# A change to a kernel

A Trainium2 kernel in raw Bass. Each change is traced through the code before it is run; then its result is given, and at the end why.

## The inputs

From the reference program:

~~~python
D_MODEL = 1024
BATCH = 1
SEQ = 512
DEPTH = 2
N_MIXERS = 2
POOL_WINDOWS = (2, 4, 8, 16)
N_POOL_GROUPS = len(POOL_WINDOWS)
POOL_GROUP_DIM = D_MODEL // N_POOL_GROUPS
HEAD_DIM = 64
N_HEADS = D_MODEL // HEAD_DIM
DIL_CONFIGS = ((128, 1), (512, 4), (2048, 16))
N_DIL_GROUPS = len(DIL_CONFIGS)
ATTN_WIDTH = N_HEADS * HEAD_DIM
QKV_WIDTH = N_DIL_GROUPS * 3 * ATTN_WIDTH
D_FF = 2816
MACARON_WEIGHT = 0.5
ALPHA = (2.0 * DEPTH) ** 0.25
BETA = (8.0 * DEPTH) ** -0.25
LN_EPS = 1e-5
MASK_VALUE = -1e30
RET_HEADS = 4
RET_DK = 64
RET_DV = 128
RET_CHUNK = 128
RET_THETA = 10000.0
DSA_HEADS = 8
DSA_KV_HEADS = 2
DSA_DH = 64
DSA_ROT = DSA_DH // 4
ROPE_THETA = 500000.0
IDX_HEADS = 4
IDX_DH = 64
IDX_ROT = IDX_DH // 4
TOPK_MAX = 256
Q_BLOCK = 128
GLA_HEADS = 4
GLA_DK = 64
GLA_DV = 128
GLA_RANK = 16
GLA_TAU = 16.0
GLA_CHUNK = 64
N_BRANCH = 3
RMS_EPS = 1e-6
RET_W = RET_HEADS * RET_DV
DSA_W = DSA_HEADS * DSA_DH
GLA_W = GLA_HEADS * GLA_DV
_drawn_inputs = setup_inputs
def setup_inputs(seed=0):
    out = dict(first_inputs(seed))
    for name, value in second_inputs(seed + 1).items():
        if name != "x":
            out[name + "_2"] = value
    return out
def setup_inputs(seed=0):
    import zlib
    import numpy as np
    out = dict(_drawn_inputs(seed))
    spreads = {}
    factors = {'pre_norm_2': 5.792,
     'post_norm_2': 8.0,
     'gla_w_lr_2': 8.0,
     'gla_b_lr_2': 49.888,
     'w_br_dsa_2': 4.236}
    for name, (base, spread) in spreads.items():
        noise = np.random.default_rng([zlib.crc32(name.encode()), seed]).standard_normal(out[name].shape)
        drawn = base * np.exp(spread * noise) if base else spread * noise
        out[name] = jnp.asarray(drawn.astype(out[name].dtype))
    for name, factor in factors.items():
        out[name] = (out[name] * factor).astype(out[name].dtype)
    return out
~~~

## The kernel

This version passes the check below. Parts that the changes do not touch are left out, as marked.

~~~python
from contextlib import ExitStack, contextmanager
import numpy as np
import concourse.bass as bass
from concourse import mybir
from concourse.alu_op_type import AluOpType as ALU
ACT = mybir.ActivationFunctionType
AX = mybir.AxisListType
F32 = mybir.dt.float32
F32R = mybir.dt.float32r
I32 = mybir.dt.int32
U8 = mybir.dt.uint8
P = 128
T = 512
LINE = 1024
TT = T // P
D = 1024
KT = D // P
# ... lines 18 to 21 left out
ADA_GROUP = DEPTH * 3 * D // (FT // 2 + 1)
# ... lines 23 to 26 left out
PAD = 8
# ... lines 28 to 38 left out
RET_Q, RET_K, RET_V, RET_G = 0, 256, 512, 1024
# ... lines 40 to 44 left out
def constants():
# ... lines 46 to 48 left out
    c["identity"] = np.eye(P, dtype=f32)
# ... lines 50 to 59 left out
    d1 = np.where(pd <= 64, 4.0 * pd, BIG).astype(f32)
    d2 = np.where(pd % 4 == 0, 4.0 * pd, BIG).astype(f32)
    c["dist12"] = np.concatenate([d1, d2], axis=1)
    n = 3 * HEADS
    slopes = (2.0 ** (-8.0 * np.arange(1, n + 1) / n)).astype(f32).reshape(3, HEADS)
    c["slopes"] = (slopes.reshape(3, QUADS, 4).transpose(1, 0, 2)).reshape(1, n).astype(f32)
    for name, rot, theta in (("ret", 64, 10000.0), ("dsa", 16, 500000.0)):
# ... lines 67 to 80 stand in the diff
    c["decay"] = np.concatenate(decay, axis=1).astype(f32)
    c["causal"] = np.where(p[None, :] > p[:, None], f32(-BIG), f32(0)).astype(f32)
    masks = []
    for l in range(7):
        b = p >> l
        masks.append((b[None, :] % 2 == 1) & (b[:, None] == b[None, :] - 1))
# ... lines 87 to 92 left out
        self.sem, self.made, self.rolled = sem, 0, None
    def now(self):
        return self.made if self.rolled is None else self.rolled + self.made
    def up(self, ins):
        ins.then_inc(self.sem, 1)
        self.made += 1
        return self.now()
@contextmanager
def rolled(eng, count, raised):
    with eng.Fori(0, count) as i:
        before = {}
        for s, per in raised.items():
# ... lines 105 to 107 left out
    for s, per in raised.items():
# ... lines 109 to 113 left out
FFN = dict(gate_act=FT, hid=FT, hid_hi=FT, hid_lo=FT, z_ready=KT + 2)
HALF = T // 2
WHOLE = KT - 2
TAIL = KT + 2
NORM = dict(zsum_ready=1, mean_ready=1, shifted=KT, tail_mm=2, sq_ready=TAIL, sums_ready=2, off_ready=2, off_squared=2, var_part=2, var_ready=2,
# ... lines 119 to 121 left out
POOLED = dict(u_ready=KT, mixed=KT, mixed_hi=KT, mixed_lo=KT, y_full=KT, y_hi=KT, y_lo=KT, z_ready=KT + 2)
QUAD_PAIRS = 2 * 4
ATTN_PAIRS = QUADS * QUAD_PAIRS
ATTN = dict(scored=ATTN_PAIRS, near_done=ATTN_PAIRS, sc_ready=3 * ATTN_PAIRS, nbias=2 * ATTN_PAIRS, probs=2 * ATTN_PAIRS, normed=2 * ATTN_PAIRS,
            t_done=3 * ATTN_PAIRS, pt_copied=3 * ATTN_PAIRS, pv_done=ATTN_PAIRS, lin_ev=18 * QUADS,
            qk_low=4 * QUADS, o_hi=2 * QUADS, o_lo=2 * QUADS, z_ready=KT + 2)
MIXER_ORDER = ("idx_q", "idx_k", "ret_q", "ret_k", "ret_v0", "ret_v1", "ret_g0", "ret_g1",
               "dsa_q0", "dsa_q1", "dsa_kv", "dsa_g0", "dsa_g1", "gla_k", "gla_q", "lr", "mix_ret",
               "gla_v0", "gla_v1", "gla_g0", "gla_g1", "mix_dsa", "mix_gla", "out")
FILL = MIXER_ORDER[2:22]
INDEX_PAIRS = 3 * 2
DSA_PAIRS = 4 * 4
SINGLE = (DSA_PAIRS - 2, DSA_PAIRS)
RET_STEPS = 2 * 4
ROPES = 3 + 4 + 5
# ... lines 137 to 143 stand in the diff
             lr_mm=2, la_parts=2, la_ready=2, ex_ready=2 * LEVELS * 2, qk_ready=2 * LEVELS * 2,
             lvl_mm=2 * 2 * 10, lvl_cp=2 * 2 * 8, la_next=2 * (LEVELS - 1), so_cp=8,
             e_sq=2 * KT, e_var=2, e_root=2, e_std=2, e_scaled=2 * KT, xh_ready=3 * KT, acts=3 * KT,
             tail_mm=2, o_ev=4, o_sq=TAIL, o_add=WHOLE - 2, o_sum=1, o_var=2, o_root=2, o_std=2, o_scaled=2 * KT, x_out=2 * KT)
class Stage:
    def __init__(self, kind, index, per, base, chunk0):
        self.kind, self.index, self.per, self.base, self.chunk0 = kind, index, per, base, chunk0
        self.index_in_kind = 0
    def at(self, name, n):
        return self.base.get(name, 0) + n
def add(*parts):
    out = {}
    for part in parts:
        for k, v in part.items():
            out[k] = out.get(k, 0) + v
    return out
PRIMED = dict(acc=4, w_lo=8, gate_act=2, hid=2, hid_lo=2, z_ready=4)
SIGNALS = ("acc w_hi w_lo gate_act hid hid_hi hid_lo z_ready zsum_ready mean_ready shifted tail_mm sums_ready off_ready off_squared var_ready logs centred sq_ready "
           "var_part std_ready t_ready x_ready xh_ready acts dve_step act_step "
           "u_ready y_mm mixed mixed_hi mixed_lo y_full y_hi y_lo "
           "scored near_done qk_low sc_ready nbias probs t_done pt_copied pv_done normed lin_ev o_hi o_lo "
           "rot rope_done angles waves idx_mm idx_relu idx_acc kd_ready ikd_ready br_full br_hi br_lo "
           "ret_mm st_ready head_done hsq hvar hstd lr_mm la_parts la_ready ex_ready qk_ready lvl_mm lvl_cp "
           "e_sq e_var e_root e_std e_scaled o_ev o_sq o_add o_sum o_var o_root o_std o_scaled x_out ada_mul ada_mm ada_out mod_ready la_next so_cp ga_ready dv_turned dv_ready dsa_out g_done og_done").split()
class Kernel:
    def __init__(self, nc, dram, stages, ctx):
        self.nc, self.dram, self.ctx = nc, dram, ctx
        self.plan(stages)
        sb = self.sb
# ... lines 173 to 184 left out
        self.freq = sb("freq", [P, 2])
# ... lines 186 to 197 left out
        self.ps = ctx.enter_context(nc.psum_tensor("ps", [P, 8, T], F32))
        sem = lambda n: ctx.enter_context(nc.semaphore(n))
        self.s = {n: Signal(sem(n)) for n in SIGNALS}
        for n, v in PRIMED.items():
            self.s[n].made = v
        self.landed = [[sem(f"landed_{slot}_{part}") for part in ("first", "second")] for slot in ("even", "odd")]
        self.x_in = [sem(f"x_in_{pair}") for pair in range(KT // 2)]
        self.consts_in = sem("consts_in")
        self.out_done = sem("out_done")
# ... lines 207 to 212 stand in the diff
    def sb(self, name, shape, dt=F32, ctx=None):
        return (ctx or self.ctx).enter_context(self.nc.sbuf_tensor(name, shape, dt))
    def plan(self, stages):
        self.stages, self.segments, chunk = [], [], 0
        base = dict(PRIMED)
        for kind, index in stages:
            per, segs = self.describe(kind)(index)
            self.stages.append(Stage(kind, index, per, dict(base), chunk))
            self.stages[-1].index_in_kind = sum(o.kind == kind for o in self.stages) - 1
# ... lines 222 to 225 left out
            for k, v in per.items():
                base[k] = base.get(k, 0) + v
        self.end = base
        self.chunks = chunk
    def describe(self, kind):
        return dict(start=self.stage_start, ffn=self.stage_ffn, pool=self.stage_pool, attn=self.stage_attn,
# ... lines 232 to 246 left out
        out, at = [], 0
# ... lines 248 to 257 left out
    def each_chunk(self, eng, raised, body):
        for c0, count, loads in self.segments:
# ... lines 260 to 262 left out
            else:
                n = len(loads)
                with rolled(eng, count, {self.s[k]: n * per for k, per in raised.items()}) as i:
                    for q, load in enumerate(loads):
                        body(c0 + q + i * n, (c0 + q) // 2 + i * (n // 2), (c0 + q) % 2, load, i)
    def sp_weights(self, sp):
        def load(c, turn, slot, parts, i):
            sp.wait_ge(self.s["w_lo"].sem, 4 * c + 4)
            at = 0
            for half, part in enumerate(parts):
                k, width = part[2], part[4]
                if len(part) == 6:
                    dst = self.w_raw[:, slot, 0:k * P].rearrange("p (k n) -> p k n", k=k)[:, :, part[5]:part[5] + width]
                else:
                    dst = self.w_raw[:, slot, at:at + k * width].rearrange("p (k n) -> p k n", k=k)
                sp.dma_start(dst, self.part_source(part, i)).then_inc(self.landed[slot][half], 16)
                at += k * width
        self.each_chunk(sp, {}, load)
    def pool_weights(self, pool):
        s = self.s
        pool.wait_ge(self.setup, 1)
        def split(c, turn, slot, parts, i):
            n = sum(part[2] * part[4] for part in parts)
            raw, hi, lo = (b[:, slot, 0:n] for b in (self.w_raw, self.wh, self.wl))
            first = 0 if len(parts[0]) == 6 else parts[0][2] * parts[0][4]
            pool.wait_ge(self.landed[slot][0], turn * 16 + 16)
# ... lines 289 to 291 left out
            def high(q):
                if (q + 1) * n // 4 > first >= q * n // 4:
                    pool.wait_ge(self.landed[slot][1], turn * 16 + 16)
# ... lines 295 to 303 left out
        self.each_chunk(pool, dict(w_hi=4, w_lo=4), split)
# ... lines 305 to 314 left out
    def product(self, pe, slot, k, width, c0, out, xs, start=True, stop=True, before=None, count=True, t0=0, order=None):
        xh, xl = xs
        order = order or range(k)
        for t in order:
# ... lines 319 to 321 left out
            for q, (a, b) in enumerate(((self.wh, xh), (self.wh, xl), (self.wl, xh))):
                mm = self.nc.tensor.matmul(out, a[:, slot, w], b(t), start=start and t == order[0] and q == 0,
# ... lines 324 to 327 left out
    def x_tile(self, pe, st, later=0):
# ... lines 329 to 331 left out
    def stage_start(self, index):
        return dict(xh_ready=2 * KT, acts=KT), []
# ... lines 334 to 346 left out
    def act_start(self, act, st):
        act.sem_inc(self.s["gate_act"].sem, PRIMED["gate_act"])
        src = self.dram["x_t"].rearrange("(k p) t -> p k t", p=P)
        for pair in range(KT // 2):
            tiles = slice(2 * pair, 2 * pair + 2)
            act.dma_start(self.x[:, tiles], src[:, tiles]).then_inc(self.x_in[pair], 16)
        consts = self.consts()
        def load(first, last):
            for dst, src in consts[first:last]:
                act.dma_start(dst, src).then_inc(self.consts_in, 16)
# ... lines 357 to 404 left out
    def half(ap, h, residue=False):
# ... lines 406 to 426 left out
    def pe_half_sums(self, pe, st, h, parts=(0, 1, 2)):
# ... lines 428 to 446 left out
    def pe_first(self, pe, st, residue=False):
        s, c = self.s, st.chunk0
        before = self.stages[self.stages.index(st) - 1]
# ... lines 450 to 474 left out
    def pe_last(self, pe, st, chunks, xs, residue=False, sums=None):
        s = self.s
        xh, xl = xs
        at = 0
# ... lines 479 to 503 left out
    def dve_norm_sums(self, dve, st, ev, out_done, residue=False):
# ... lines 505 to 515 left out
        def sums(n, src, m):
# ... lines 517 to 519 left out
            ins = nc.vector.tensor_tensor(out, src[:, 0] if m == 1 else out, src[:, m], ALU.add)
# ... lines 521 to 561 left out
    def act_norm(self, act, st):
        nc, s = self.nc, self.s
        u, eps = self.ln_of(st.kind, st.index)
        def square(m, h=None):
            if h is None:
# ... lines 567 to 570 left out
                out, src = self.squares[:, m], self.x[:, m]
            else:
                act.wait_ge(s["z_ready"].sem, st.at("z_ready", WHOLE + 2 * h + m + 1))
                out, src = self.tail_square(m, h), self.half(self.x[:, WHOLE + m], h)
            s["sq_ready"].up(nc.scalar.activation(out, src, ACT.Square))
# ... lines 576 to 603 left out
        def first(turn):
            for m in range(KT):
# ... lines 606 to 611 left out
                if m >= 5:
                    turn(m - 5)
# ... lines 614 to 720 left out
    def pe_entry(self, pe, st):
        s, c = self.s, st.chunk0
        before = self.stages[self.stages.index(st) - 1]
        for h in range(2):
# ... lines 725 to 732 left out
            if h == 0:
                pe.wait_ge(s["lin_ev"].sem, st.at("lin_ev", 0))
# ... lines 735 to 784 left out
    def pe_exit_sums(self, pe, st, h, parts=(0, 1, 2)):
# ... lines 786 to 796 left out
    def act_exit(self, act, st):
# ... lines 798 to 811 left out
        for m in range(WHOLE):
            act.wait_ge(s["acc"].sem, self.acc(self.chunk_of(st, "out", m // 2), m % 2))
            t = s["lin_ev"].up(nc.scalar.activation(self.mx_o[:, m], self.ps[:, m % 2], ACT.Copy, scale=0.5))
            act.wait_ge(s["lin_ev"].sem, t)
# ... lines 816 to 881 left out
    def stage_ffn(self, n):
        i, half = divmod(n, 2)
# ... lines 884 to 891 left out
        norm = dict(NORM)
# ... lines 893 to 904 left out
        s, c0, ps = self.s, st.chunk0, self.ps
# ... lines 906 to 944 left out
    def act_ffn(self, act, st):
# ... lines 946 to 963 left out
        if self.mixes and not self.splits(st.kind, st.index):
            self.act_positions(act, st)
            for table in (1, 0):
                self.act_waves(act, st, table)
        self.act_norm(act, st)
    def dve_ffn(self, dve, st):
# ... lines 970 to 987 left out
        if self.mixes and not self.splits(st.kind, st.index):
            for table in (1, 0):
                self.dve_angles(dve, st, table)
# ... lines 991 to 1009 left out
    def pe_out(self, pe, st, c1, xs, before=None, residue=False, begun=0):
# ... lines 1011 to 1040 left out
        s, ps = self.s, self.ps
# ... lines 1042 to 1060 left out
        nc, s, ps = self.nc, self.s, self.ps
# ... lines 1062 to 1093 left out
    def dve_pool(self, dve, st):
        nc, s, ps = self.nc, self.s, self.ps
# ... lines 1096 to 1099 left out
        def windows(j):
            g = POOL_ORDER[j]
            src, w, a, b = self.padded[:, j % 2], T + 2 * PAD, self.win_a, self.win_b
            dve.wait_ge(s["u_ready"].sem, st.at("u_ready", 2 * j + 2))
            for level in range(g + 1):
# ... lines 1105 to 1107 left out
                self.dve_then(dve, nc.vector.tensor_tensor(a[:, :, lo:hi], src[:, :, lo - back:hi - back],
                                                           src[:, :, lo + ahead:hi + ahead], ALU.add))
                src, a, b = a, b, a
            for e, at in enumerate((PAD, T)):
                edge = src[:, :, at:at + PAD]
                self.dve_then(dve, nc.vector.tensor_tensor(edge, edge, self.edges[:, g, e].unsqueeze(1).to_broadcast([P, 2, PAD]), ALU.mult))
            for m in range(2):
                u = ps[:, 2 * j + m]
                s["mixed"].up(nc.vector.scalar_tensor_tensor(u, src[:, m, PAD:PAD + T], 0.5 ** (g + 1), u, ALU.mult, ALU.subtract))
# ... lines 1117 to 1139 left out
    Q_SCALE = -E ** -0.5
# ... lines 1141 to 1144 left out
    def memory_attn(self, own):
        sb = self.sb
# ... lines 1147 to 1153 left out
        for name in ("at_oh", "at_ol"):
            base = self.nc.sbuf_base
            assert base % LINE == 0
            sb(name + "_arena", [P, KT * T], F32, own)
            heads = self.nc.alloc_sbuf_tensor_at(name, [P, KT, T], F32R, offset=base)
            self.at_v_odd.append(self.nc.alloc_sbuf_tensor_at(name + "_v", [P, 2, 256], F32, offset=base + (KT - 1) * T * 4))
# ... lines 1160 to 1179 left out
    def pe_attn_scores(self, pe, st, i):
        nc, s, ps = self.nc, self.s, self.ps
        quad, tile, r = self.attn_pair(i)
        own = slice(r * P, (r + 1) * P)
        pe.wait_ge(s["lin_ev"].sem, st.at("lin_ev", 2 * self.tile_chunk(i // 4) + 6))
# ... lines 1185 to 1203 left out
        nc, s, ps = self.nc, self.s, self.ps
# ... lines 1205 to 1225 left out
    def pe_attn_out(self, pe, st, i):
        nc, s, ps = self.nc, self.s, self.ps
        quad, tile, r = self.attn_pair(i)
        if i % 4 == 0:
            pe.wait_ge(s["lin_ev"].sem, st.at("lin_ev", 2 * self.tile_chunk(i // 4 + 1)))
# ... lines 1231 to 1291 left out
    def pe_attn_half(self, pe, st, tile, j, m):
# ... lines 1293 to 1295 left out
        pe.wait_ge(s["lin_ev"].sem, st.at("lin_ev", n - 3 if (tile, j) == (0, 2) else n - 1))
# ... lines 1297 to 1320 left out
    def pe_attn_project(self, pe, st, tile, first=0):
# ... lines 1322 to 1324 left out
    def pe_attn_begin_out(self, pe, st):
        s, c = self.s, st.chunk0 + 9 * QUADS
        arrive = self.arrival(pe, c, KT)
        for m, ks in ((0, range(6)), (1, range(6)), (0, (6,)), (1, (6,))):
            pe.wait_ge(s["lin_ev"].sem, st.at("lin_ev", 18 * QUADS - 1 + m))
# ... lines 1330 to 1377 left out
        self.pe_out(pe, st, c1, self.heads_out(), before=lambda t: pe.wait_ge(s["o_lo"].sem, st.at("o_lo", t + 1)), residue=True, begun=KT - 1)
    def act_attn_half(self, act, st, tile, j, m):
        s = self.s
        c, at = self.tile_chunk(tile) + j, tile % 2
        src = self.ps[:, self.attn_bank(tile, j, m)]
        act.wait_ge(s["acc"].sem, self.acc(st.chunk0 + c, m))
        scale = 1.0
        if j < 3:
            dst = self.at_qk0[:, m, at] if j == 0 else (self.at_q, self.at_k)[m][:, j - 1, at]
            scale = 1.0 if m else self.Q_SCALE
        elif j == 3:
            dst, src = self.at_v[:, 0:2, 2 * m:2 * m + 2, at * P:(at + 1) * P], src.rearrange("q (r g n) -> q g r n", r=2, g=2)
        else:
            dst, src = self.third_values(tile // 2, m), src.rearrange("q (r n) -> q r n", r=2)
        s["lin_ev"].up(self.nc.scalar.activation(dst, src, ACT.Copy, scale=scale))
# ... lines 1393 to 1423 left out
    def dve_attn_qk_low(self, dve, st, tile, parts=(0, 1)):
        s = self.s
        for m in parts:
            dve.wait_ge(s["lin_ev"].sem, st.at("lin_ev", 2 * self.tile_chunk(tile) + m + 1))
# ... lines 1428 to 1436 left out
        nc, s, ps = self.nc, self.s, self.ps
# ... lines 1438 to 1463 left out
        def ev(m):
            dve.wait_ge(s["acc"].sem, self.acc(c1 + m // 2, m % 2))
            self.wait_complete(dve, st, m)
            x = self.by_residue(self.x[:, m])
            s["z_ready"].up(nc.vector.scalar_tensor_tensor(x, x, ALPHA, ps[:, m % 4].rearrange("q (r p) -> q r p", r=4), ALU.mult, ALU.add))
        self.dve_norm_sums(dve, st, ev, lambda m: self.acc(c1 + 3, m), True)
# ... lines 1470 to 1476 stand in the diff
    def tables_at(self, st):
        n = sum(self.tables_of(o) for o in self.stages[:self.stages.index(st) + 1])
        return 16 * n
    def with_ada(self, st):
        return self.mixes and st.index == 0
    def act_ada(self, act, j, pieces):
        w = self.dram["ada_w_2"].rearrange("(k p) n -> p k n", p=P)
        for q in pieces:
            if q >= 2 or not isinstance(j, int):
                act.wait_ge(self.s["ada_mul"].sem, KT * j + 2 * (q - 1))
            src = w[:, 2 * q:2 * q + 2, bass.ds(ADA_GROUP * j, ADA_GROUP)]
            act.dma_start(self.ada_raw[q % 2][:], src).then_inc(self.ada_in[q % 2], 16)
# ... lines 1489 to 1520 left out
    def stage_mixer(self, n):
        d = self.dram
        w = d["w_in_2"][n]
        col = dict(idx_q=IDX_Q, dsa_q0=DSA_Q, dsa_q1=DSA_Q + 256, dsa_kv=DSA_KV, dsa_g0=DSA_G, dsa_g1=DSA_G + 256,
                   ret_q=RET_Q, ret_k=RET_K, ret_v0=RET_V, ret_v1=RET_V + 256, ret_g0=RET_G, ret_g1=RET_G + 256,
                   gla_q=GLA_Q, gla_k=GLA_K, gla_v0=GLA_V, gla_v1=GLA_V + 256, gla_g0=GLA_G, gla_g1=GLA_G + 256)
        branch = dict(mix_ret=d["w_br_ret_2"][n], mix_dsa=d["w_br_dsa_2"][n], mix_gla=d["w_br_gla_2"][n])
# ... lines 1528 to 1537 left out
            elif name == "mix_gla":
                gates = [self.halves(w, 0, KT, (merge[name] + 256 * mp, 0), 256) for mp in range(4)]
                both = [self.halves(branch[name], 0, 4, (512 * half, 0), 512) for half in range(2)]
                loads += [gates[0], gates[1], both[0], gates[2], gates[3], both[1]]
            elif name != "lr":
                loads += [((w, 0, KT, (merge[name] + P * m, 0), P), (branch[name], 0, 4, (P * m, 0), P)) for m in range(KT)]
        return MIXER, [(1, loads)]
# ... lines 1545 to 1551 stand in the diff
        self.causal = sb("causal", [P, P], F32, own)
        self.lr_w = sb("lr_w", [16, 256], F32, own)
        self.iw = sb("iw", [P, 4, 4], F32, own)
        self.top8 = sb("top8", [P, 8], F32, own)
        self.d_nb, self.d_den, self.d_rd = (sb(n, [P, 2, 2], F32, own) for n in ("d_nb", "d_den", "d_rd"))
        assert self.nc.sbuf_base >= self.after_hidden
        self.rope_t = sb("rope_t", [P, 2, 2, T], F32, own)
        def at(name, slot, shape, dt=F32):
            return self.nc.alloc_sbuf_tensor_at(name, shape, dt, offset=base + slot * T * 4)
        self.mx_h = at("mx_h", 16, [P, KT, T])
        self.score = at("score", 0, [P, 3 * T])
        self.iq, self.ik = at("iq", 3, [P, 2, T]), at("ik", 5, [P, T])
# ... lines 1564 to 1569 stand in the diff
        self.gk, self.gq, self.gv, self.gg = at("gk", 7, [P, 2, T]), at("gq", 26, [P, 2, T]), at("gv", 3, [P, 4, T]), at("gg", 28, [P, 4, T])
        self.gf, self.gr, self.gx = at("gf", 42, [P, T]), at("gr", 9, [P, T]), at("gx", 32, [P, 2, T])
        self.sd, self.so = at("sd", 10, [P, 2, T]), at("so", 0, [P, 2, 6 * P])
        self.br_h, self.br_l = at("br_h", 34, [P, 4, T], F32R), at("br_l", 38, [P, 4, T], F32R)
        self.mx_y, self.mx_sg, self.mx_o = at("mx_y", 16, [P, KT, T]), at("mx_sg", 24, [P, 4, T]), at("mx_o", 0, [P, KT, T])
        self.ga, self.la_part, self.z1 = self.stats[0:16, 0], self.stats[:, 0], self.stats[:, 1]
    def lin(self, name):
# ... lines 1577 to 1583 left out
    def chunk_of(self, st, name, at=0):
        return st.chunk0 + self.mixer_chunk[name] + at
    def wait_bank(self, pe, st, n):
        pe.wait_ge(self.s["lin_ev"].sem, st.at("lin_ev", max(n - 1, 0)))
# ... lines 1588 to 1590 left out
    def piece(self, slot, stride, c0, out, xs, ks, first=True, last=True):
        xh, xl = xs
        for t in ks:
            w = slice(t * stride + c0, t * stride + c0 + P)
            for q, (a, b) in enumerate(((self.wh, xh), (self.wh, xl), (self.wl, xh))):
                mm = self.nc.tensor.matmul(out, a[:, slot, w], b(t), start=first and t == ks[0] and q == 0,
# ... lines 1597 to 1609 left out
    def pe_project_pieces(self, pe, st, name, at=0, before=None):
# ... lines 1611 to 1635 left out
    def pe_low_rank(self, pe, st):
        s = self.s
        pe.wait_ge(self.lr_in, 16 * (st.index_in_kind + 1))
        pe.wait_ge(s["ga_ready"].sem, st.at("ga_ready", 1))
# ... lines 1640 to 1661 left out
    def pe_project(self, pe, st, name, mp=0, at=0, before=None, halves=(0, 1), between=None):
        c = self.chunk_of(st, name, at)
        self.wait_chunk(pe, c)
        for m in halves:
            self.wait_bank(pe, st, self.lin(name) + 2 * mp + m)
            self.product(pe, c % 2, KT, P if name == "idx_k" else 256, m * P, self.ps[:, m], self.x_parts(), before=before if m == 0 else None)
# ... lines 1668 to 1673 stand in the diff
                    yield
                    yield
                    self.act_gate(act, st, name, n)
                    yield
            elif name == "lr":
                self.act_low_rank(act, st)
# ... lines 1680 to 1687 stand in the diff
        b, what, q = name[:3], name[4], (2 if name[-1] == "1" else 0) + m
        func, scale = ACT.Copy, 1.0
        if what == "v" and name != "dsa_kv":
            cols = 256 * (q // 2)
            dst = (self.rv if b == "ret" else self.gv)[:, 2 * m:2 * m + 2, cols:cols + 256]
            ps = ps.rearrange("p (r w) -> p r w", r=2)
        elif name in ("gla_g0", "gla_g1"):
            act.wait_ge(s["mixed"].sem, st.at("mixed", 8))
            act.wait_ge(s["g_done"].sem, st.at("g_done", max(q - 1, 0)))
            dst, func, scale = self.mx_sg[:, m], ACT.Tanh, 0.5
        elif what == "g":
            dst, func = (self.rg if b == "ret" else self.dg)[:, q], ACT.Silu
        elif name == "dsa_kv":
            dst = (self.dk, self.dvt)[m][:]
        elif b == "dsa":
            dst, scale = self.dq[:, q], self.Q_SCALE
        elif b == "idx":
            dst = self.iq[:, m]
        else:
# ... lines 1707 to 1709 left out
            dst = dict(ret_q=self.rq, ret_k=self.rk, gla_q=self.gq, gla_k=self.gk)[name][:, m]
        s["lin_ev"].up(self.nc.scalar.activation(dst, ps, func, scale=scale))
    def act_low_rank(self, act, st):
        s = self.s
        for tt in range(2):
            act.wait_ge(s["lr_mm"].sem, st.at("lr_mm", tt + 1))
            s["lin_ev"].up(self.nc.scalar.activation((self.gf[:], self.z1)[tt], self.ps[:, tt], ACT.Identity,
                                                     bias=self.lr_b[:, st.index, tt:tt + 1]))
        act.wait_ge(s["lin_ev"].sem, st.at("lin_ev", self.lin("lr") + 1))
# ... lines 1719 to 1724 left out
    def act_gate(self, act, st, name, n):
# ... lines 1726 to 1731 left out
        s["lin_ev"].up(self.nc.scalar.activation(self.mx_sg[:, n % 2], self.ps[:, n % 2], ACT.Tanh, scale=0.5))
# ... lines 1733 to 1752 left out
    def dve_silu(self, dve, st, q):
        s, m = self.s, q % 2
        dve.wait_ge(s["lin_ev"].sem, st.at("lin_ev", self.lin("gla_g0") + q + 1))
        s["g_done"].up(self.nc.vector.scalar_tensor_tensor(self.gg[:, q], self.mx_sg[:, m], 1.0, self.ps[:, m], ALU.add, ALU.mult))
    def dve_mix_tile(self, dve, st, name, n):
        nc, s, b = self.nc, self.s, self.MIX_ORDER.index(name)
        dve.wait_ge(s["acc"].sem, self.acc(self.chunk_of(st, name, n), 1))
        dve.wait_ge(s["lin_ev"].sem, st.at("lin_ev", self.lin(name) + n + 1))
# ... lines 1761 to 1766 left out
    ROPE_ORDER = ("iq0", "iq1", "ik", "rq0", "rq1", "rk0", "rk1", "dq0", "dq1", "dq2", "dq3", "dk")
    def rope_tile(self, name):
        where = dict(iq=(self.iq, 1, "idx_q"), dq=(self.dq, 1, "dsa_q0"), rq=(self.rq, 0, "ret_q"), rk=(self.rk, 0, "ret_k"))
        if name == "ik":
            return self.ik[:], 1, self.lin("idx_k")
        if name == "dk":
# ... lines 1773 to 1795 stand in the diff
        dve.wait_ge(s["rope_done"].sem, t)
    def dve_angles(self, dve, st, table):
        nc, s = self.nc, self.s
        v = nc.vector
        dve.wait_ge(self.tables_in, self.tables_at(st))
        ang, n = self.sg[:, 1], self.sq[:, 0]
        self.dve_then(dve, v.tensor_copy(n, self.sg[:, 0].bitcast(I32)))
        self.dve_then(dve, v.tensor_scalar(ang, n, self.freq[:, table:table + 1], None, ALU.mult))
        out = self.rope_t[:, table, 1]
        src = ang
        for parts in ((TWO_PI_A, TWO_PI_B, TWO_PI_C), (TWO_PI_A, TWO_PI_B + TWO_PI_C)):
            self.dve_then(dve, v.tensor_scalar(n, src, 1 / (2 * np.pi), ROUND, ALU.mult, ALU.add))
            self.dve_then(dve, v.tensor_scalar(n, n, -ROUND, None, ALU.add))
            for part in parts:
                self.dve_then(dve, v.scalar_tensor_tensor(out, n, -part, src, ALU.mult, ALU.add))
                src = out
        s["angles"].up(v.tensor_scalar(out, out, PI_SAFE, -PI_SAFE, ALU.min, ALU.max))
    def act_positions(self, act, st):
        d = self.dram
        act.wait_ge(self.s["hid"].sem, st.at("hid", FT))
        for dst, src in ((self.sg[:, 0].bitcast(I32), d["positions_2"].to_broadcast([P, T])), (self.freq[:, 0:1], d["const_freq_ret"]),
                         (self.freq[:, 1:2], d["const_freq_dsa"])):
            act.dma_start(dst, src).then_inc(self.tables_in, 16)
    def act_waves(self, act, st, table):
        nc = self.nc
        act.wait_ge(self.s["angles"].sem, 2 - table)
        cos, ang = self.rope_t[:, table, 0], self.rope_t[:, table, 1]
# ... lines 1823 to 1826 left out
    def pe_index_pair(self, pe, st, u):
# ... lines 1828 to 1835 left out
        s["idx_mm"].up(mm)
    def act_index_pair(self, act, st, u):
        s, width = self.s, (u // 2 + 2) * P
        act.wait_ge(s["idx_mm"].sem, st.at("idx_mm", u + 1))
        both = self.ps[:, 6:8, 0:width]
        s["idx_relu"].up(self.nc.scalar.activation(both, both, ACT.Relu, scale=E ** -0.5))
    def dve_index_pair(self, dve, st, u):
        nc, s = self.nc, self.s
        qt, p = u // 2 + 1, u % 2
        width, at = (qt + 1) * P, self.SCORE_AT[qt]
        out = self.score[:, at:at + width]
        dve.wait_ge(s["idx_relu"].sem, st.at("idx_relu", u + 1))
        for hh in range(2):
            h = 2 * p + hh
            src, w = self.ps[:, 6 + hh, 0:width], self.iw[:, qt, h:h + 1]
            if h == 0:
                ins = nc.vector.tensor_scalar(out, src, w, 0.0, ALU.mult, ALU.add)
            else:
                ins = nc.vector.scalar_tensor_tensor(out, src, w, out, ALU.mult, ALU.add)
            dve.wait_ge(s["idx_acc"].sem, s["idx_acc"].up(ins))
        if p:
            last = self.score[:, at + qt * P:at + width]
            self.dve_then(dve, nc.vector.tensor_tensor(last, last, self.causal[:], ALU.add))
# ... lines 1859 to 1868 left out
    def pe_pair_scores(self, pe, st, i):
# ... lines 1870 to 1876 left out
        for hh in range(2):
            part = slice(64 * hh, 64 * hh + 64)
            mm = nc.tensor.matmul(self.ps[:, self.SCORE_BANK + hh, 0:width], self.dq[part, p, qt * P:(qt + 1) * P],
# ... lines 1880 to 1922 left out
    def dve_pair_scores(self, dve, st, i):
# ... lines 1924 to 1929 left out
        bias = self.causal[:] if qt == 0 else self.score[:, self.SCORE_AT[qt]:self.SCORE_AT[qt] + width]
# ... lines 1931 to 2050 left out
        nc, s, ps = self.nc, self.s, self.ps
# ... lines 2052 to 2065 left out
        for n, (j, i, w, at) in enumerate(todo):
# ... lines 2067 to 2073 left out
    def act_exps(self, act, st, tt, l):
# ... lines 2075 to 2084 left out
        for odd, src in ((1, self.gf[:]), (0, self.gr[:])):
            s["ex_ready"].up(nc.scalar.activation(self.blocks(self.gx[:, l % 2], l, odd), self.blocks(src, l, odd), ACT.Exp, scale=1 / 16))
# ... lines 2087 to 2104 left out
    def dve_level_inputs(self, dve, st, tt, l):
# ... lines 2106 to 2118 left out
        for odd, src in ((1, self.gq[:, tt]), (0, self.gk[:, tt])):
            x = self.blocks(self.gx[:, l % 2], l, odd)
            s["qk_ready"].up(v.tensor_tensor(x, x, self.blocks(src, l, odd), ALU.mult))
    def dve_level_copy(self, dve, st, tt, l):
        nc, s = self.nc, self.s
        mask = self.masks[:, 7 if l < 0 else l].unsqueeze(1).to_broadcast([P, TT, P])
        for hh in range(2):
# ... lines 2126 to 2128 left out
            dst = self.sd[:, hh].rearrange("p (a t) -> p a t", a=TT)
            src = self.ps[:, self.level_bank(tt, l, hh)].rearrange("p (a t) -> p a t", a=TT)
            s["lvl_cp"].up(nc.vector.copy_predicated(dst, mask, src))
    def pe_gla_out(self, pe, st, tt):
        nc, s, ps = self.nc, self.s, self.ps
        pe.wait_ge(s["lvl_cp"].sem, st.at("lvl_cp", 16 * (tt + 1)))
        pe.wait_ge(s["so_cp"].sem, st.at("so_cp", 4 * (tt + 1)))
        pe.wait_ge(s["lin_ev"].sem, st.at("lin_ev", self.lin("gla_g0")))
# ... lines 2137 to 2148 left out
    def pe_mixer(self, pe, st):
        s, ps = self.s, self.ps
        if st.index_in_kind == 0:
            pe.wait_ge(self.tables_in, self.tables_at(st))
        self.pe_rope(pe, st, "iq0")
        self.pe_rope(pe, st, "iq1")
        n = self.lin("idx_k") + 1
        pe.wait_ge(s["lin_ev"].sem, st.at("lin_ev", n))
        rows = slice(64, 96)
        for r in range(TT):
            mm = self.nc.tensor.transpose(ps[:, 1, r * 32:(r + 1) * 32], self.ik[rows, r * P:(r + 1) * P], self.identity[rows, rows])
        s["acc"].up(mm)
        self.pe_rope(pe, st, "ik")
        fill = self.pe_fill(pe, st)
        for _ in range(3):
            next(fill)
        pe.wait_ge(s["ikd_ready"].sem, st.at("ikd_ready", 1))
        for u in range(INDEX_PAIRS):
# ... lines 2167 to 2174 stand in the diff
        self.pe_ret_scores(pe, st, 0)
        next(fill)
        for i in range(RET_STEPS):
            if i + 1 < RET_STEPS:
                self.pe_ret_scores(pe, st, i + 1)
            next(fill)
            self.pe_ret_out(pe, st, i)
            if i == 3:
                next(fill)
# ... lines 2184 to 2198 stand in the diff
                for j in range(TT):
                    mm = self.nc.tensor.transpose(ps[:, 3, j * P:(j + 1) * P], self.dvt[:, j * P:(j + 1) * P], self.identity[:])
                s["dv_turned"].up(mm)
        for i in range(DSA_PAIRS + 1):
            if i < DSA_PAIRS:
                self.pe_pair_scores(pe, st, i)
# ... lines 2205 to 2236 left out
        s, ps, name = self.s, self.ps, "mix_gla"
# ... lines 2238 to 2251 left out
        gates(0, between=lambda m: self.pe_head(pe, st, 6 + m))
        gates(1)
        branch(0)
        gates(2)
        gates(3)
        branch(1)
# ... lines 2258 to 2265 stand in the diff
        nc, s, ps = self.nc, self.s, self.ps
        d, n = self.dram, st.index
        act.dma_start(self.decay[:], d["const_decay"].rearrange("p (h t) -> p h t", h=4)).then_inc(self.decay_in, 16)
        act.dma_start(self.lr_w[:], d["gla_w_lr_2"][n]).then_inc(self.lr_in, 16)
        for m in range(2):
            self.act_evict(act, st, "idx_q", m)
        c = self.chunk_of(st, "idx_k")
        act.wait_ge(s["acc"].sem, self.acc(c, 0))
        s["lin_ev"].up(nc.scalar.activation(self.ik[:], ps[:, self.IDX_K_BANK], ACT.Copy))
        s["ga_ready"].up(nc.scalar.activation(self.ga, ps[LOW_AT:LOW_AT + 16, self.IDX_K_BANK], ACT.Copy))
        act.wait_ge(s["acc"].sem, self.acc(c, 1))
        s["lin_ev"].up(nc.scalar.activation(self.iw[:], ps[:, 1, 0:P].rearrange("p (r w) -> p r w", r=4)[:, :, 0:4], ACT.Copy, scale=0.5))
# ... lines 2278 to 2280 left out
        for u in range(INDEX_PAIRS):
# ... lines 2282 to 2319 left out
        for tt in range(2):
            for l in range(-1, LEVELS):
# ... lines 2322 to 2328 left out
                if tt == 0 and l == 4:
                    act.wait_ge(s["lin_ev"].sem, st.at("lin_ev", self.lin("lr") + 2))
# ... lines 2331 to 2347 left out
        for head in range(4):
            self.act_branch_hi(act, st, 8 + head)
# ... lines 2350 to 2355 left out
    def act_last_gate(self, act, st, m):
# ... lines 2357 to 2359 left out
        s["lin_ev"].up(self.nc.scalar.activation(self.mx_sg[:, m % 4], self.ps[:, m % 2], ACT.Tanh, scale=0.5))
    def dve_last_tile(self, dve, st, m):
        nc, s = self.nc, self.s
        dve.wait_ge(s["acc"].sem, self.acc(self.chunk_of(st, "mix_gla", self.LAST_BRANCHES[m // 4]), m % 4 // 2))
        dve.wait_ge(s["lin_ev"].sem, st.at("lin_ev", self.lin("mix_gla") + m + 1))
# ... lines 2365 to 2371 left out
    def dve_mixer(self, dve, st):
        nc, s, ps = self.nc, self.s, self.ps
# ... lines 2374 to 2378 left out
        dve.wait_ge(s["lin_ev"].sem, st.at("lin_ev", self.lin("idx_k") + 2))
        for u in range(INDEX_PAIRS):
# ... lines 2381 to 2383 left out
        for name in ("rq0", "rq1", "rk0", "rk1"):
# ... lines 2385 to 2387 left out
        dve.wait_ge(self.decay_in, 16 * (st.index_in_kind + 1))
        self.dve_ret_decay(dve, st, 0)
        for i in range(RET_STEPS):
            if i + 1 < RET_STEPS:
                self.dve_ret_decay(dve, st, i + 1)
            if i == 2:
                self.dve_rope(dve, st, "dq0")
            if i == 3:
                self.dve_rope(dve, st, "dq1")
                self.dve_ret_head(dve, st, 0)
                self.dve_ret_head(dve, st, 1)
                self.dve_rope(dve, st, "dq2")
                self.dve_branch_lo(dve, st, 0)
                self.dve_branch_lo(dve, st, 1)
            if i == 4:
                self.dve_rope(dve, st, "dq3")
            if i == 5:
                self.dve_rope(dve, st, "dk")
                for kv in range(2):
                    for half in range(2):
                        s["kd_ready"].up(nc.vector.tensor_copy(self.kd[64 * half:64 * half + 64, kv], self.dk[64 * kv:64 * kv + 64]))
# ... lines 2409 to 2458 left out
        for head in range(4):
            self.dve_branch_lo(dve, st, 8 + head)
# ... lines 2461 to 2472 left out
    def sp_end(self, sp, st):
        dst = self.dram["out_t"].rearrange("(k p) t -> p k t", p=P)
        for h in range(2):
            for m in range(0, KT, 2):
                sp.wait_ge(self.s["x_out"].sem, st.at("x_out", KT * (h - 2) + m + 2))
                sp.dma_start(dst[:, m:m + 2, HALF * h:HALF * (h + 1)], self.x[:, m:m + 2, HALF * h:HALF * (h + 1)]).then_inc(self.out_done, 16)
        sp.wait_ge(self.out_done, 16 * KT)
    def walk(self, eng, programs):
        for st in self.stages:
            if st.kind in programs:
                programs[st.kind](eng, st)
    def check_counts(self):
        for n, v in self.end.items():
            assert self.s[n].made == v or n in ("acc", "w_lo"), (n, self.s[n].made, v)
        assert self.s["acc"].made == PRIMED["acc"] + 2 * self.chunks
    def programs(self, block):
        @block.sync
        def _(sp):
            self.sp_weights(sp)
            self.walk(sp, dict(end=self.sp_end))
# ... lines 2493 to 2497 left out
        def _(pe):
            self.walk(pe, dict(start=self.pe_start, ffn=self.pe_ffn, pool=self.pe_pool, attn=self.pe_attn,
                               mixer=self.pe_mixer))
        @block.scalar
        def _(act):
            self.walk(act, dict(start=self.act_start, ffn=self.act_ffn, pool=self.act_pool, attn=self.act_attn,
                               mixer=self.act_mixer))
        @block.vector
        def _(dve):
            self.walk(dve, dict(start=self.dve_start, ffn=self.dve_ffn, pool=self.dve_pool, attn=self.dve_attn,
# ... lines 2508 to 2528 left out
def arrays(inputs):
    out = {n: np.ascontiguousarray(a) for n, a in inputs.items()
# ... lines 2531 to 2538 left out
    for n, a in CONSTANTS.items():
        out["const_" + n] = a
    return out
def kernel(**inputs):
# ... lines 2543 to 2545 left out
    given = {"in_" + n: a for n, a in arrays(inputs).items()}
    dram = {n[3:]: nc.dram_tensor(n, a.shape, mybir.dt.from_np(a.dtype), kind="ExternalInput").ap() for n, a in given.items()}
    dram["out_t"] = nc.dram_tensor("out_t", (D, T), F32, kind="ExternalOutput").ap()
# ... lines 2549 to 2551 left out
~~~

## The check

Each version is built for the chip and then run in the instruction-level simulator with its race detector on. The run must end, and the outputs must be finite and agree with the reference within bounds. A version can fail by a data race, a semaphore race, a deadlock, NaN or inf, wrong values, a read of memory that it has not written, or a refusal by the build. The simulator fills memory that was never written with NaN and refuses most reads of bytes that still belong to an earlier tile. The race detector takes semaphore waits and drains, with what follows from them, as order. Queue order serves between TensorE's matmuls and transposes, except in the row-tile case below; on another engine it does not order a compute instruction's write after an earlier compute instruction's read, whatever the distance. It also counts as data races, when nothing orders them, two engines on one PSUM bank and 32-partition quadrant, reads included; two matmuls from different row tiles of one tiling mode into one bank and quadrant; and two Pool instructions in which different Q7 cores both read or both write the same 16 partitions, the cores being counted from each operand's start partition. A wait on an engine's compute instruction covers its earlier compute instructions. Most reads of SBUF or PSUM bytes last written under another tensor's name are refused, padding included.

## Change 1, to the kernel above

~~~diff
--- before.py
+++ after.py
@@ -67,14 +67,15 @@
         half = rot // 2
         freq = np.zeros(64, f32)
         base = (theta ** (-np.arange(half) * 2.0 / rot)).astype(f32)
-        freq[:half] = base
+        freq[:half] = -base
         freq[half:rot] = base
         swap = np.zeros((64, 64), f32)
         for i in range(half):
-            swap[i, i + half] = -1.0
+            swap[i, i + half] = 1.0
             swap[i + half, i] = 1.0
         c["freq_" + name] = np.tile(freq, 2).reshape(P, 1)
-        c["swap_" + name] = np.kron(np.eye(2, dtype=f32), swap).T.copy()
+        if name == "dsa":
+            c["swap_dsa"] = np.kron(np.eye(2, dtype=f32), swap).T.copy()
     log_g = np.log1p(-np.exp2(-5.0 - np.arange(4, dtype=f32))).astype(f32)
     rel = (np.arange(T)[None, :] - p[:, None]).astype(f32)
     decay = [np.where(rel >= 0, np.exp(lg * np.maximum(rel, 0)), 0.0) for lg in log_g]
@@ -137,7 +138,7 @@
 LEVELS = 9
 MIXER = dict(scored=DSA_PAIRS, sc_ready=DSA_PAIRS, nbias=DSA_PAIRS, probs=2 * DSA_PAIRS, normed=2 * DSA_PAIRS,
              t_done=DSA_PAIRS, pt_copied=DSA_PAIRS, pv_done=DSA_PAIRS, dsa_out=4,
-             lin_ev=2 * 20 + 4 * KT - 2, ga_ready=1, rot=ROPES, rope_done=ROPES, idx_mm=INDEX_PAIRS, idx_relu=INDEX_PAIRS,
+             lin_ev=2 * 20 + 4 * KT - 2, ga_ready=1, rot=3, rope_done=ROPES, idx_mm=INDEX_PAIRS, idx_relu=INDEX_PAIRS,
              idx_acc=2 * INDEX_PAIRS, kd_ready=4, ikd_ready=1, dv_turned=1, dv_ready=1,
              br_full=8, br_hi=12, br_lo=12, mixed=24, g_done=4,
              ret_mm=RET_STEPS, st_ready=RET_STEPS, head_done=8, hsq=8, hvar=8, hstd=8, og_done=4,
@@ -207,6 +208,7 @@
         self.setup = sem("setup")
         self.tables_in = sem("tables_in")
         self.lr_in = sem("lr_in")
+        self.turned_in = {name: sem("turned_" + name + "_in") for name in self.ROPE_SLOT}
         self.decay_in = sem("decay_in")
         self.ada_in = [sem("ada_even"), sem("ada_odd")]
         self.allocate()
@@ -1470,7 +1472,7 @@
     @staticmethod
     def tables_of(stage):
         if stage.kind == "mixer":
-            return 0 if stage.index_in_kind else 4
+            return 0 if stage.index_in_kind else 3
         if stage.kind == "ffn":
             return 3 if stage.index == 2 * DEPTH - 1 else 0
         return dict(pool=1, attn=3).get(stage.kind, 0)
@@ -1545,7 +1547,8 @@
     def memory_mixer(self, own):
         sb = self.sb
         self.masks = sb("masks", [P, 8, P], I32, own)
-        self.swap = sb("swap", [P, 2, P], F32, own)
+        self.swap = sb("swap", [P, P], F32, own)
+        sb("swap_pad", [P, P], F32, own)
         base = self.nc.sbuf_base
         assert base % LINE == 0
         sb("mx_arena", [P, 43 * T], F32, own)
@@ -1564,6 +1567,7 @@
         self.dq, self.dk, self.dvt, self.dv = at("dq", 3, [P, 4, T]), at("dk", 7, [P, T]), at("dvt", 8, [P, T]), at("dv", 9, [P, 4, P])
         self.kd, self.dg = at("kd", 10, [P, 2, T]), at("dg", 12, [P, 4, T])
         self.d_sc, self.d_pr, self.d_pt = at("d_sc", 28, [P, 2, T]), at("d_pr", 30, [P, 2, T]), at("d_pt", 32, [P, 2, T])
+        self.turned = {name: at("turned_" + name, slot, [P, T]) for name, slot in self.ROPE_SLOT.items()}
         self.rq, self.rk, self.rv = at("rq", 16, [P, 2, T]), at("rk", 18, [P, 2, T]), at("rv", 20, [P, 4, T])
         self.rg, self.decay = at("rg", 24, [P, 4, T]), at("decay", 30, [P, 4, T])
         self.st = at("st_a", 28, [P, 2, T]), at("st_b", 36, [P, 2, T])
@@ -1668,6 +1672,7 @@
             if between:
                 between(m)
     def act_fill(self, act, st):
+        turn = None
         for name in FILL:
             if name in ("mix_ret", "mix_dsa"):
                 for n in range(KT):
@@ -1680,8 +1685,11 @@
             else:
                 for m in range(2):
                     yield
+                    if turn:
+                        self.act_turn(act, st, turn)
                     yield
                     self.act_evict(act, st, name, m)
+                    turn = self.ROPE_TILES[name][m] if name in self.ROPE_TILES else None
     def act_evict(self, act, st, name, m):
         s, ps = self.s, self.ps[:, m]
         act.wait_ge(s["acc"].sem, self.acc(self.chunk_of(st, name), m))
@@ -1773,23 +1781,34 @@
             return self.dk[:], 1, self.lin("dsa_kv")
         buf, table, chunk = where[name[:2]]
         return buf[:, int(name[2])], table, self.lin(chunk) + int(name[2])
+    ROPE_SLOT = dict(rq0=28, rq1=29, rk0=36, rk1=37, dq0=38, dq1=39, dq2=40, dq3=41, dk=42)
+    ROPE_TILES = dict(ret_q=("rq0", "rq1"), ret_k=("rk0", "rk1"), dsa_q0=("dq0", "dq1"), dsa_q1=("dq2", "dq3"), dsa_kv=("dk", None))
     @staticmethod
     def rope_bank(n):
-        return 2 + n % 4 if n < 7 else 2
+        return 2 + n
+    def act_turn(self, act, st, name):
+        buf, table, half = self.rope_tile(name)
+        act.wait_ge(self.s["lin_ev"].sem, st.at("lin_ev", half + 1))
+        n = 8 if table else 32
+        for head in (0, 64):
+            for a, b in ((head, head + n), (head + n, head)):
+                act.dma_start(self.turned[name][a:a + n], buf[b:b + n]).then_inc(self.turned_in[name], 16)
     def pe_rope(self, pe, st, name):
         s = self.s
         n = self.ROPE_ORDER.index(name)
         src, table, half = self.rope_tile(name)
         pe.wait_ge(s["lin_ev"].sem, st.at("lin_ev", half + 1))
-        if n >= 4:
-            pe.wait_ge(s["rope_done"].sem, st.at("rope_done", n - 3 if n < 7 else n))
-        s["rot"].up(self.nc.tensor.matmul(self.ps[:, self.rope_bank(n)], self.swap[:, table], src, start=True, stop=True))
+        s["rot"].up(self.nc.tensor.matmul(self.ps[:, self.rope_bank(n)], self.swap[:], src, start=True, stop=True))
     def dve_rope(self, dve, st, name):
         nc, s = self.nc, self.s
         n = self.ROPE_ORDER.index(name)
         buf, table, _ = self.rope_tile(name)
-        turned = self.ps[:, self.rope_bank(n)]
-        dve.wait_ge(s["rot"].sem, st.at("rot", n + 1))
+        if n < 3:
+            turned = self.ps[:, self.rope_bank(n)]
+            dve.wait_ge(s["rot"].sem, st.at("rot", n + 1))
+        else:
+            turned = self.turned[name][:]
+            dve.wait_ge(self.turned_in[name], 4 * 16 * (st.index_in_kind + 1))
         self.dve_then(dve, nc.vector.tensor_tensor(turned, turned, self.rope_t[:, table, 1], ALU.mult))
         self.dve_then(dve, nc.vector.tensor_tensor(buf, buf, self.rope_t[:, table, 0], ALU.mult))
         t = s["rope_done"].up(nc.vector.tensor_tensor(buf, buf, turned, ALU.add))
@@ -2167,8 +2186,6 @@
             self.pe_index_pair(pe, st, u)
             next(fill)
             next(fill)
-        for name in ("rq0", "rq1", "rk0", "rk1"):
-            self.pe_rope(pe, st, name)
         for _ in range(8):
             next(fill)
         pe.wait_ge(s["rope_done"].sem, st.at("rope_done", 7))
@@ -2184,15 +2201,9 @@
                 self.pe_head(pe, st, 0)
                 next(fill)
                 self.pe_head(pe, st, 1)
-                self.pe_rope(pe, st, "dq2")
                 next(fill)
                 next(fill)
-                self.pe_rope(pe, st, "dq3")
             next(fill)
-            if i in (1, 2):
-                self.pe_rope(pe, st, f"dq{i - 1}")
-            if i == 4:
-                self.pe_rope(pe, st, "dk")
             if i == 5:
                 pe.wait_ge(s["lin_ev"].sem, st.at("lin_ev", self.lin("dsa_kv") + 2))
                 pe.wait_ge(s["hstd"].sem, st.at("hstd", 2))
@@ -2258,8 +2269,7 @@
     def act_tables(self, act, st):
         d = self.dram
         act.wait_ge(self.s["mod_ready"].sem, 2)
-        for dst, src in ((self.swap[:, 0], d["const_swap_ret"]),
-                         (self.swap[:, 1], d["const_swap_dsa"]), (self.causal[:], d["const_causal"]),
+        for dst, src in ((self.swap[:], d["const_swap_dsa"]), (self.causal[:], d["const_causal"]),
                          (self.masks[:], d["const_level_masks"].rearrange("p (l t) -> p l t", l=8))):
             act.dma_start(dst, src).then_inc(self.tables_in, 16)
     def act_mixer(self, act, st):
~~~

### Trace

1. The hunks, in order.
- Constants: `freq[:half] = -base`, `swap[i, i + half] = 1.0`; only `swap_dsa` is kept.
- `MIXER`: `rot=3` instead of `ROPES`.
- New semaphores `turned_in[name]`, nine of them.
- `tables_of`: mixer 4 to 3 DMAs on `tables_in`.
- `swap` becomes `[P, P]`, plus an unused `swap_pad [P, P]`.
- New aliases `turned_<name>` `[P, T]` in `mx_arena` slots 28, 29, 36 to 42.
- `act_fill`: calls `act_turn` one half after each eviction of a rope tile.
- `rope_bank` is `2 + n`; new `act_turn` (four SBUF to SBUF DMAs); `pe_rope` loses its `rope_done` wait; `dve_rope` reads `self.turned[name]` for n >= 3.
- `pe_mixer`: the `pe_rope` calls for rq, rk, dq, dk are removed.
- `act_tables`: three DMAs.

2. Signs. Old first half: x[i]·cos + (∓x[i+half])·sin(θ). New: the angle of row i < half is −θ, cos is unchanged, sin changes sign, and turned[i] = +x[i+half]. With the old `.T` and `lhsT.T @ rhs`, old turned[i] = swap[i, i+half]·x[i+half] = −x[i+half]. So −x·sin θ before, +x·sin(−θ) now: equal. The second half keeps +base and +x[i]. The range reduction in `dve_angles` rounds and clamps symmetrically with `PI_SAFE`, `-PI_SAFE`. The values agree where the rows are written.

3. Counts. `pe_rope` remains for "iq0", "iq1", "ik": three `rot` increments, matching `rot=3`; banks 2, 3, 4 as the old `2 + n % 4` gave for n = 0, 1, 2. The removed wait applied only to n >= 4. All three use table 1, and `self.swap[:]` now holds `const_swap_dsa`. `act_tables` issues swap, causal, masks: 3 × 16, matching `tables_of`. `swap` plus `swap_pad` is 2 × 512 bytes per partition, as the old `[P, 2, P]`, so `base % LINE == 0` still holds.

4. Is every tile turned? `FILL` runs ret_q, ret_k, ret_v0, ..., dsa_q0, dsa_q1, dsa_kv, dsa_g0. Trip (ret_q, 0): turn None, evict, turn = rq0. Trip (ret_q, 1): turn rq0, evict, turn = rq1. (ret_k, 0): rq1. (ret_k, 1): rk0. (ret_v0, 0): rk1, then None. (dsa_q0, 1): dq0; (dsa_q1, 0): dq1; (dsa_q1, 1): dq2; (dsa_kv, 0): dq3; (dsa_kv, 1): dk, then None. Nine turns, each once per stage.

5. Semaphore `turned_in[name]`: two heads × two pairs = 4 DMAs × 16 = 64 per stage. DVE waits `4 * 16 * (st.index_in_kind + 1)`: 64 in the first mixer, 128 in the second. That is the full count, which the Trainium skill, "DMA: Bandwidth & Descriptors", names as the only value that means all data landed. Second-stage increments come from `act_turn` after second-stage evictions, far behind the first-stage wait.

6. Source order. `act_turn` waits `lin_ev >= half + 1`, the increment of the eviction that wrote `buf`; for rq0 that is `lin("ret_q") + 1`. DVE writes `buf` in place only after the wait for 64, so the DMA read of `buf` is finished, and the eviction is ordered before DVE through ACT's wait and the DMA.

7. Rows written for ret tiles, `table = 0`, `n = 32`: head 0 writes rows 0:32 from 32:64 and 32:64 from 0:32; head 64 writes 64:96 and 96:128. All 128 partitions of `turned_rq0` and the other three are covered.

8. Rows written for dsa tiles, `table = 1`, `n = 8`: head 0 writes rows 0:8 and 8:16; head 64 writes 64:72 and 72:80. That is 32 of 128 partitions. Question: does `dve_rope` read only those? It takes `turned = self.turned[name][:]` and issues `tensor_tensor(turned, turned, self.rope_t[:, table, 1], ALU.mult)` over all 128 partitions × 512 columns. Rows 16:64 and 80:128 are read. The old matmul wrote all 128 PSUM partitions, with zeros from the zero rows of `swap`. No printed line writes those rows under the name `turned_dq0`: the only writer of `self.turned` is `act_turn`.

9. What lies there? `turned_dq0` is slot 38, the first slot of `br_l` (38 to 41); dq1 to dq3 are slots 39 to 41; `turned_dk` is slot 42, shared with `gf`. `mx_arena` is allocated in `memory_mixer`, over space used by earlier stages or by none. The unwritten rows hold either bytes last written under another name, which the check refuses to read, or memory never written. The factor is sin(0) = 0 on those rows, since `freq` is zero beyond `rot`, but the read itself is the fault, and NaN × 0 would stay NaN. The first such read is `self.dve_rope(dve, st, "dq0")` at `i == 2` of the first mixer, on every schedule.

10. Does anything fail before it? The ret turns write slots 28, 29, 36, 37. Slot 28, 29 is `st_a`, `d_sc` and the first half of `gg`; 36, 37 is `st_b` and the upper half of `br_h`. PE waits `rope_done >= 7` before `pe_ret_scores`, and DVE runs the rq and rk ropes, each ending in `dve.wait_ge(s["rope_done"].sem, t)`, before `dve_ret_decay` writes any state. So later writers of those slots follow the reads. `decay` occupies 30 to 33, clear of all nine slots. Earlier users of these slots under the previous stage are in lines left out.

11. Slot 38 onward against `br_l`: `dve_branch_lo(dve, st, 0)` and `1` write slots 38, 39 at `i == 3`, after the ropes of dq0 and dq1 on DVE, each closed by its `rope_done` wait. Slots 40, 41 are read at `i == 3` and `i == 4`; the writes of heads 2, 3 are in left-out lines. These come after the read of step 9 in any case.

12. Deadlock. DVE now waits on ACT reaching the half after each eviction. rk1 is turned at (ret_v0, 0), between its two yields, before the eviction's `acc` wait; PE runs eight `next(fill)` steps before waiting on `rope_done >= 7`. The turn of dq0 follows eviction (dsa_q0, 0) and one yield. How ACT's `next(fill)` calls interleave with its waits on DVE is in left-out lines, so no cycle is shown.

13. Removed PE waits. The calls dropped `lin_ev` and `rope_done` waits. `dve_rope` "dk" precedes the `kd` copies on DVE as before. PE's transposes of `dvt` keep `lin_ev >= lin("dsa_kv") + 2`. PE's reuse of banks 2 to 4 after the iq and ik ropes is behind `ikd_ready` and `rope_done >= 7`, except uses in left-out lines.

14. Legality. The DMAs are plain float32 copies on the ACT queue with contiguous 2 KiB rows and partitions in dim 0. The DVE operations now take two SBUF inputs, both starting at partition 0, so the quadrants match.

15. Weighing. Signs, counts and semaphore values agree. One fault is certain on every schedule: `dve_rope` for "dq0" reads 96 partitions of `turned_dq0` that no DMA wrote, and the same holds for dq1 to dq3 and dk. A race with earlier users of the slots is possible but not shown. The forecast is a refused read of memory not written under that name, at `i == 2` of the first mixer stage.

Verdict before the run: it reads memory that it has not written, or goes out of bounds (chance of passing: 3 in 100).

### Result

The version read memory that it had not written, or went out of bounds.

~~~text
RuntimeError: Attempt to read data for sbuf tensor turned_dq0_70 (id: 87) accessed memory that's potentially conflicting with
  - hid_l (line 216, 
~~~

## Trying a fix

Steps 8 and 9 found this fault: the message refuses the read of turned_dq0, whose slot 38 still holds bytes of hid_l; the message is cut after "line 216,". The repair must confine the products and sums of dq0 to dq3 and dk to partitions 0:16 and 64:80, the only rows that act_turn fills.

~~~diff
--- before.py
+++ after.py
@@ -1810,7 +1810,11 @@
             turned = self.turned[name][:]
             dve.wait_ge(self.turned_in[name], 4 * 16 * (st.index_in_kind + 1))
-        self.dve_then(dve, nc.vector.tensor_tensor(turned, turned, self.rope_t[:, table, 1], ALU.mult))
+        parts = (slice(0, 16), slice(64, 80)) if n >= 3 and table else (slice(0, P),)
+        for rows in parts:
+            self.dve_then(dve, nc.vector.tensor_tensor(turned[rows], turned[rows], self.rope_t[rows, table, 1], ALU.mult))
         self.dve_then(dve, nc.vector.tensor_tensor(buf, buf, self.rope_t[:, table, 0], ALU.mult))
-        t = s["rope_done"].up(nc.vector.tensor_tensor(buf, buf, turned, ALU.add))
+        for rows in parts[:-1]:
+            self.dve_then(dve, nc.vector.tensor_tensor(buf[rows], buf[rows], turned[rows], ALU.add))
+        t = s["rope_done"].up(nc.vector.tensor_tensor(buf[parts[-1]], buf[parts[-1]], turned[parts[-1]], ALU.add))
         dve.wait_ge(s["rope_done"].sem, t)
     def dve_angles(self, dve, st, table):
~~~

Each read of a dsa turned tile now lies in rows that four DMAs wrote. Other rows have sine zero, so leaving out their sum changes nothing. rope_done still rises once per tile, and both SBUF inputs start at partition 0 or at 64. The extra dve_then calls should be free of a fixed count. The main risk is a race on slots 36 to 42, or a deadlock, in left-out lines that the first fault hid. Chance of passing: 76 in 100.

The patched version passed the check.

The run confirms that keeping the sine product and the sum to written rows closes the refused read, with no race or deadlock behind it; the patched version was not run on a chip. It cures the fault, at two more `dve_then` calls per dsa tile. "The repair must confine" is too strong: `act_turn` could fill the other rows, with a higher wait. That `dve_then` has no fixed count was a guess at left-out lines.

## Why change 1 failed

The check's rule decides it: most reads of bytes last written under another tensor's name are refused, and this multiply's read is one of them, whatever factor the values then meet. In the kernel before the change the same multiply read a PSUM bank that the `swap` matmul wrote on all 128 partitions, so no row was left unwritten.

On a chip (not run) the stale bytes meet the same zero factor: finite ones would likely vanish, NaN or inf would not.

The trace in hindsight. Steps 8 and 9 decided it. One clause of step 8 is too broad: `act_turn` is not the only writer of `self.turned`, since the first multiply of `dve_rope` writes `turned` in place, but only with what it has just read, so the conclusion stands. The message settles step 9's open choice: the bytes were refused as conflicting with an earlier tensor, not as untouched memory. Steps 10, 11, 12 and 13 rested partly on left-out lines. The patched version keeps the same slots, turn order and removed waits and passed, so the possible race with earlier users of the slots is not reported. That pass also bears out the sign argument of step 2 in the simulator.

To carry over. When partial DMAs replace a matmul that wrote every partition of a tile, list the partitions written for each parameter value and compare them with the range the consumer reads, even where the factor applied there is zero. Where that factor is zero and the result is added, the consumer can leave those partitions out.
